# A change to a kernel

A Trainium2 kernel in raw Bass. Each change is traced through the code before it is run; then its result is given, and at the end why.

## The inputs

From the reference program:

~~~python
D_MODEL = 1024
BATCH = 1
SEQ = 128
DEPTH = 2
DEC_BATCH = 1
DEC_SEQ = 128
PAST_LEN = 128
F32 = jnp.float32
GRID_W = 64
HEAD_DIM = 64
HEADS_PER_GROUP = D_MODEL // (4 * HEAD_DIM)
MIX_WIDTH = 4 * HEADS_PER_GROUP * HEAD_DIM
WIN_HEADS = HEADS_PER_GROUP
WIN_KV_HEADS = WIN_HEADS // 2
WINDOW = 128
BLOCK = 128
DIFF_HEADS = HEADS_PER_GROUP
DIFF_HALF = HEAD_DIM // 2
MLA_HEADS = HEADS_PER_GROUP
MLA_Q_RANK = 3 * D_MODEL // 16
MLA_KV_RANK = D_MODEL // 8
MLA_NOPE = HEAD_DIM
MLA_ROPE = HEAD_DIM // 2
MLA_VDIM = HEAD_DIM
NA_HEADS = HEADS_PER_GROUP
NA_ROWS = 8
NA_COLS = 16
D_FF = ((8 * D_MODEL // 3 + 127) // 128) * 128
N_EXPERTS = 8
TOP_K = 2
D_FF_EXPERT = 7 * D_MODEL // 2
ROPE_THETA = 10000.0
EPS = 1e-6
NEG_INF = -1e30
DENSE_KEY_LIMIT = 2048
Q_BLOCK = 128
IN_WIDTH = sum(IN_SIZES)
kernel_name = 'hybrid_diffusion_parallel_heads_step'
~~~

The reference program's inputs, by name, type and shape:

~~~text
x_prompt: float32 [1, 128, 1024]
x_sample: float32 [1, 128, 1024]
cache_win_k: float32 [1, 2, 2, 128, 64]
cache_win_v: float32 [1, 2, 2, 128, 64]
cache_diff_k: float32 [1, 2, 4, 128, 64]
cache_diff_v: float32 [1, 2, 4, 128, 64]
cache_mla_ckv: float32 [1, 2, 128, 128]
cache_mla_kpe: float32 [1, 2, 128, 32]
cache_na_k: float32 [1, 2, 4, 128, 64]
cache_na_v: float32 [1, 2, 4, 128, 64]
c: float32 [1, 1024]
c_ctx: float32 [1024]
w_ada: float32 [2, 1024, 6144]
b_ada: float32 [2, 6144]
norm_mix_pre: float32 [2, 1024]
norm_mix_post: float32 [2, 1024]
norm_ffn_pre: float32 [2, 1024]
norm_ffn_post: float32 [2, 1024]
w_in: float32 [2, 1024, 2400]
w_o: float32 [2, 1024, 1024]
win_sink: float32 [2, 4]
diff_lq1: float32 [2, 32]
diff_lk1: float32 [2, 32]
diff_lq2: float32 [2, 32]
diff_lk2: float32 [2, 32]
diff_subln: float32 [2, 64]
mla_q_norm: float32 [2, 192]
mla_kv_norm: float32 [2, 128]
mla_wuq: float32 [2, 192, 384]
mla_wukv: float32 [2, 128, 512]
na_rpb: float32 [2, 4, 15, 31]
ffn_w_gate: float32 [1, 1024, 2816]
ffn_w_up: float32 [1, 1024, 2816]
ffn_w_down: float32 [1, 2816, 1024]
moe_router: float32 [1, 1024, 8]
moe_w_gate: float32 [1, 8, 1024, 3584]
moe_w_up: float32 [1, 8, 1024, 3584]
moe_w_down: float32 [1, 8, 3584, 1024]
~~~

## The kernel

This version passes the check below. Parts that the changes do not touch are left out, as marked.

~~~python
import math
from contextlib import ExitStack
import numpy as np
import concourse.bass as bass
from concourse import mybir
F32 = mybir.dt.float32
F32R = mybir.dt.float32r
I32 = mybir.dt.int32
ALU = mybir.AluOpType
ACT = mybir.ActivationFunctionType
AX = mybir.AxisListType.X
P = 128
# ... lines 13 to 155 left out
def program(nc, ins, outs):
# ... lines 157 to 160 left out
    with ExitStack() as ctx:
# ... lines 162 to 199 left out
        h_hi = sb("h_hi", [P, 512], F32R)
# ... lines 201 to 244 left out
        ps = ctx.enter_context(nc.psum_tensor("ps", [P, 8, 512], F32))
# ... lines 246 to 374 left out
        def _(sp):
# ... lines 376 to 476 left out
        def _(pool):
# ... lines 478 to 639 left out
        def _(act):
# ... lines 641 to 746 left out
            def ffn():
# ... lines 748 to 750 left out
                def h_round(f):
                    act.wait_ge(f_T, f + 1)
                    act.activation(h_hi[:, :], ps[:, 0, :], ACT.Copy).then_inc(f_hi, 1)
# ... lines 754 to 785 left out
            def moe(p):
# ... lines 787 to 790 left out
                def h_round(n):
                    act.wait_ge(m_T, n + 1)
                    act.activation(h_hi[:, :], ps[:, 0, :], ACT.Copy).then_inc(m_hi, 1)
# ... lines 794 to 973 left out
        def _(dve):
# ... lines 975 to 1170 left out
            def ffn():
# ... lines 1172 to 1175 left out
                def h_rest(f):
                    dve.wait_ge(f_hi, f + 1)
                    dve.tensor_sub(h_lo[:, :], ps[:, 0, :], h_hi[:, :]).then_inc(f_lo, 1)
# ... lines 1179 to 1260 left out
            def moe(p):
# ... lines 1262 to 1266 left out
                def h_rest(n):
                    dve.wait_ge(m_hi, n + 1)
                    dve.tensor_sub(h_lo[:, :], ps[:, 0, :], h_hi[:, :]).then_inc(m_lo, 1)
# ... lines 1270 to 1470 left out
        def _(pe):
# ... lines 1472 to 1719 left out
                    last = pe.transpose(o_T(s)[:, k // 4, cols(k % 4, P)], xn[:, s, cols(k, P)], ident())
                last.then_inc(oT, 1)
            def out_projection(l):
                out_T(l, 0)
                for n in OUT_ADA[l]:
                    ada(l, n)
                for j in range(2):
                    for s in range(2):
                        if j == 0:
                            pe.wait_ge(o_hi, 2 * l + s + 1)
                            pe.wait_ge(o_lo, 2 * l + s + 1)
                        for h in range(2):
                            last = products_of(s, wo_u(l, j) + h, [(ps[:, 2 + 2 * s + j, :], *xcols(s, 4 * h + k), cols(k, 512),
                                                                    h == 0 and k == 0, h == 1 and k == 3) for k in range(4)])
                            if j == s == h == 0:
                                out_T(l, 1)
                        if s == 0:
                            last.then_inc(y_mm0, 1)
                        if j == s == 0:
                            pe.wait_ge(g_evac, 2 * l + 1)
                            columns(l, 4)
                ada(l, 22 - 2 * l)
                norm_T(l, 1, 0)
                ada(l, 23 - 2 * l)
                for n in (22, 23) if l else (4, 5, 6, 7):
                    ada(1, n)
            def dense():
                def gate_up(t, c, up):
                    products(t, c, [(ps[:, 6 + s, 256 * up:256 * up + 256], *xcols(s, k), cols(k, 256), k == 0, k == KT - 1)
                                    for s in range(2) for k in range(KT)])
                def hidden_T(f):
                    pe.wait_ge(f_h, f + 1)
                    for s in range(2):
                        for r in range(2):
                            last = pe.transpose(ps[:, 0, cols(2 * s + r, P)], hid[:, 256 * s + P * r:256 * s + P * r + P], ident())
                    last.then_inc(f_T, 1)
                def down(t, c, f, first=False, final=False):
                    pe.wait_ge(f_hi, f + 1)
                    pe.wait_ge(f_lo, f + 1)
                    products(t, c, [(ps[:, 2 + 2 * s + n, :], h_hi[:, 256 * s + P * r:256 * s + P * r + P],
                                     h_lo[:, 256 * s + P * r:256 * s + P * r + P], slice(1024 * r + 512 * n, 1024 * r + 512 * n + 512),
                                     first and r == 0, final and r == 1)
                                    for s in range(2) for r in range(2) for n in range(2)])
                def block(c, f):
                    pe.wait_ge(f_h, f + 1)
                    gate_up(0, c, 0)
                    hidden_T(f)
                    if f == 0:
                        columns(0, 5)
                    if f == 1:
                        gate_cols(0, 1, 1)
                    if f == 3:
                        pe.wait_ge(g_evac, 2)
                        columns(1, 1)
                    gate_up(0, c + 1, 1)
                    if f == 0:
                        pe.wait_ge(row_evac, SECTIONS.index((1, 1)) + 1)
                    down(0, c + 2, f, first=f == 0)
                    if f == 8:
                        ada(1, 0)
                        ada(1, 1)
                for s in range(2):
                    if s:
                        pe.wait_ge(row_evac, SECTIONS.index((0, 5)) + 1)
                    for up in range(2):
                        products_of(s, FFN_U + up,
                                    [(ps[:, 6 + s, 256 * up:256 * up + 256], *xcols(s, k), cols(k, 256), k == 0, k == KT - 1)
                                     for k in range(KT)], None if up else lambda h: norm_ready(0, 1, s, h))
                        if s == up == 0:
                            norm_T(0, 1, 1)
                for f in range(NFF - 1):
                    block(FFN_U + 2 + 3 * f, f)
                f, c = NFF - 1, FFN_U + 3 * NFF - 1
                hidden_T(f)
                pe.wait_ge(f_hi, f + 1)
                pe.wait_ge(f_lo, f + 1)
                for s in range(2):
                    last = products_of(s, c, [(ps[:, 2 + 2 * s + n, :], h_hi[:, 256 * s + P * r:256 * s + P * r + P],
                                               h_lo[:, 256 * s + P * r:256 * s + P * r + P],
                                               slice(1024 * r + 512 * n, 1024 * r + 512 * n + 512), False, r == 1)
# ... lines 1800 to 1807 stand in the diff
                    for k in range(KT):
                        last = pe.matmul(ps[:, 2, cols(s, NE)], hT[s][:, cols(k, P)], rtr[:, k, :], start=k == 0, stop=k == KT - 1)
# ... lines 1810 to 1821 stand in the diff
                for n, pair in enumerate(((up, None), (one, up), (one, one))):
                    for s, m in enumerate(pair):
                        if m is not None:
                            last = pe.matmul(ps[:, 3, cols(n, NE)], m, mask[s], start=s == 0, stop=s == 1 or pair[1] is None)
                last.then_inc(r_pos, 1)
# ... lines 1827 to 1832 stand in the diff
                            last = pe.matmul(ps[:, 4 + k // 4, cols(k % 4, P)], hrow[s][:, cols(k, P)], pick[:, s, :] if p else pick_all[:, 0, s, :],
                                             start=s == 0, stop=s == 1)
                        if k % 4 == 3:
                            last.then_inc(m_gath, 1)
                def gathered_T(n):
                    pe.wait_ge(m_grow, 16 * n)
                    for k in range(KT):
                        last = pe.transpose(ps[:, 4 + k // 4, cols(k % 4, P)], g_row[:, cols(k, P)], ident())
                        if k % 4 == 3:
                            last.then_inc(m_gath, 1)
                def slots(half):
                    pe.wait_ge(m_pick, 2)
                    for t in range(2):
                        if half:
                            pe.transpose(ps[:, 1, cols(t, P)], pick_all[:, NE - 1, t, :], ident())
                    for e in range(4 * half, 4 * half + 4):
                        for s in range(2):
                            last = pe.matmul(ps[:, 1, 256 + 2 * e:258 + 2 * e], pick_all[:, e, s, :], slot_in[:, s, e, :], start=s == 0, stop=s == 1)
                    if half:
                        last.then_inc(m_bT, 1)
                def slot_T():
                    for t in range(2):
                        pe.transpose(ps[:, 1, cols(t, P)], pick[:, t, :], ident())
                    for t in range(2):
                        last = pe.matmul(ps[:, 1, 256:257], pickw[:, t, :], cst[:, C_ONE:C_ONE + 1], start=t == 0, stop=t == 1)
                    last.then_inc(m_bT, 1)
                def gate_up(t, c, up, x=None):
                    for h in range(2):
                        if x is not None:
                            pe.wait_ge(m_xhi, 2 * x + (h + 1))
                            pe.wait_ge(m_xlo, 2 * x + (h + 1))
                        products(t, c + h, [(ps[:, 6 + up, :], *xcols(0, 4 * h + k), cols(k, 512), h == 0 and k == 0, h == 1 and k == 3)
                                            for k in range(4)])
                def hidden_T(n):
                    pe.wait_ge(m_h, n + 2)
                    for r in range(4):
                        last = pe.transpose(ps[:, 0, cols(r, P)], hid[:, cols(r, P)], ident())
                    last.then_inc(m_T, 1)
                def down(t, c, n, first=False, final=False):
                    pe.wait_ge(m_hi, n + 1)
                    pe.wait_ge(m_lo, n + 1)
                    for h in range(2):
                        products(t, c + h, [(ps[:, 2 + q, :], h_hi[:, cols(2 * h + r, P)], h_lo[:, cols(2 * h + r, P)],
                                             slice(1024 * r + 512 * q, 1024 * r + 512 * q + 512),
                                             first and h == 0 and r == 0, final and h == 1 and r == 1)
                                            for r in range(2) for q in range(2)])
                def down_last(t, c, n):
                    pe.wait_ge(m_hi, n + 1)
                    pe.wait_ge(m_lo, n + 1)
                    for q in range(2):
                        for h in range(2):
                            pe.wait_ge(hi_done, 6 * t + (c + h + 1))
                            for r in range(2):
                                w, f = slice(1024 * r + 512 * q, 1024 * r + 512 * q + 512), cols(2 * h + r, P)
                                pe.matmul(ps[:, 2 + q, :], h_hi[:, f], split_hi(c + h, w), start=False, stop=False, skip_group_check=True)
                                last = pe.matmul(ps[:, 2 + q, :], h_lo[:, f], split_hi(c + h, w), start=False, stop=False, skip_group_check=True)
                            if q:
                                last.then_inc(hi_used, 1)
                            pe.wait_ge(lo_done, 6 * t + (c + h + 1))
                            for r in range(2):
                                w, f = slice(1024 * r + 512 * q, 1024 * r + 512 * q + 512), cols(2 * h + r, P)
                                last = pe.matmul(ps[:, 2 + q, :], h_hi[:, f], split_lo(c + h, w), start=False, stop=h == r == 1, skip_group_check=True)
                            if q:
                                last.then_inc(used, 1)
                        if q == 0:
                            last.then_inc(m_col0, 1)
                def combine_last():
                    pe.wait_ge(m_back, 1)
                    for h in range(2):
                        pe.wait_ge(m_lhi, h + 1)
                        pe.wait_ge(m_llo, h + 1)
                        for s in range(2):
                            pe.matmul(ps[:, 4 - 2 * s + h, :], back[:, s, :], y_hi[:, cols(h, 512)], start=True, stop=False)
                            last = pe.matmul(ps[:, 4 - 2 * s + h, :], back[:, s, :], y_lo[:, cols(h, 512)], start=False, stop=True)
                            if h:
                                last.then_inc(m_c, 1)
                def combine(e):
                    pe.wait_ge(m_y0, e + 8)
                    pe.wait_ge(m_y1, e + 1)
                    pe.wait_ge(m_back, e + 2)
# ... lines 1913 to 2053 left out
~~~

## The check

Each version is built for the chip and then run in the instruction-level simulator with its race detector on. The run must end, and the outputs must be finite and agree with the reference within bounds. A version can fail by a data race, a semaphore race, a deadlock, NaN or inf, wrong values, a read of memory that it has not written, or a refusal by the build. The simulator fills memory that was never written with NaN and refuses most reads of bytes that still belong to an earlier tile.

## Change 1, to the kernel above

~~~diff
--- before.py
+++ after.py
@@ -1800,8 +1800,12 @@
                                               for r in range(2) for n in range(2)])
                     if s == 0:
                         last.then_inc(y_mm0, 1)
+            def warm(n):
+                for _ in range(n):
+                    pe.matmul(ps[:, 3, P:512], h_hi[:, 0:P], h_hi[:, P:512], start=True, stop=True)
             def route():
                 pe.wait_ge(in_rtr, 16)
+                warm(3)
                 for s in range(2):
                     for h in range(2):
                         pe.wait_ge(nh[h], 6 + s + 1)
@@ -1810,12 +1814,14 @@
                     if s:
                         last.then_inc(r_mm, 1)
                     else:
+                        warm(2)
                         norm_T(1, 1, 1)
                         columns(1, 5)
                     for k in range(KT):
                         last = pe.transpose(ps[:, 4 * s + k // 4, cols(k % 4, P)], hT[s][:, cols(k, P)], ident())
                     last.then_inc(r_rowT, 1)
                 gate_cols(1, 1, 6)
+                warm(3)
                 pe.wait_ge(r_diff, 1)
                 up, one = cst[:, C_UP:C_UP + P], cst[:, C_ONE:C_ONE + P]
                 mask = [rt[:, 5, cols(s, NE)] for s in range(2)]
@@ -1827,6 +1833,8 @@
             def moe(p):
                 b = MOE_U + 42 * NE * p
                 def gather(n):
+                    if p == 0:
+                        warm(5)
                     pe.wait_ge(m_pick, n + 3 if p else 1)
                     for k in range(KT):
                         for s in range(2):
~~~

### Trace

1. The diff, hunk by hunk.
   - Hunk 1 defines `warm(n)`: n matmuls into `ps[:, 3, P:512]`, bank 3, columns 128 to 511. They read `h_hi[:, 0:P]` and `h_hi[:, P:512]`. `route` gains `warm(3)` after the `in_rtr` wait.
   - Hunk 2 adds `warm(2)` after the s = 0 router matmuls and `warm(3)` before the `r_diff` wait.
   - Hunk 3 adds `warm(5)` in `gather` for p == 0, before the `m_pick` wait.
   - No semaphore is added or moved.

2. Operand legality. The stationary slice is [128, 128] and the moving slice [128, 384], both F32R in SBUF. The output is 384 fp32, 1536 bytes, from byte 512 to byte 2048, so it ends exactly at the 2 KiB bank boundary. Each matmul has `start=True, stop=True`, a complete group. This closes without a fault.

3. Is `h_hi` written before the first warm? ACT's ffn `h_round(f)` writes all of `[P, 512]` and increments `f_hi`. The last dense block executes `pe.wait_ge(f_hi, f + 1)` with f = NFF - 1. `route` belongs to layer 1, as its `norm_T(1, 1, 1)` and `gate_cols(1, 1, 6)` show. The call site is left out, but that order means the bytes are written and already waited for on PE.

4. Could the next `h_hi` write overtake a warm read? ACT's moe `h_round(0)` waits for `m_T >= 1`. That increment hangs on the last transpose of `hidden_T(0)`, later on PE than gather's warms. The Trainium skill's TensorE page says MATMULs start and complete in program order, so `m_T` covers these reads.

5. Does the first `warm(3)` overwrite a live projection result? `out_projection(1)` puts s = 0 in banks 2 and 3, s = 1 in banks 4 and 5. It then runs `norm_T(1, 1, 0)`. The body is left out; by name it transposes the normalised s = 0 rows, which would depend on both halves of that output, bank 3 included. No printed line contradicts this. The banks used by `ada`, `columns` and `gate_cols` are not printed, so nothing is charged to them.

6. `warm(2)` follows the s = 0 logits in `ps[:, 2, 0:8]`. `r_mm` is incremented only for s = 1, and the warms use bank 3. The row transposes go to banks 0, 1, 4 and 5. DVE or ACT work on those does not meet bank 3.

7. `warm(3)` before `r_diff` precedes the position matmuls in `ps[:, 3, cols(n, NE)]`, columns 0 to 23. It clears bank bits, but each n begins with `start=s == 0`: n = 0 has one matmul, n = 1 and n = 2 have two. Their sums are unaffected, and PE order puts these warms before them. Values stay right.

8. After the third n, `last.then_inc(r_pos, 1)` releases the reader of the positions. That is the last line of `route`. In `moe(0)`, the first expert needs its gathered rows. `gather(0)` supplies them, while `slots` wants `m_pick >= 2`. Before the change, `gather(0)` began with `pe.wait_ge(m_pick, 1)`. Picks are computed from positions in bank 3, so that wait kept PE idle until the reader had read the positions that they need. What follows `r_pos` now?

9. `warm(5)` is issued ahead of the `m_pick` wait. In the PE queue the order is therefore: position matmuls, `r_pos` +1, later five writes to bank 3 columns 128 to 511, then the `m_pick` wait. The consumer, VectorE or ScalarE since only these can read PSUM, starts reading columns 0 to 23 on the same `r_pos`. No semaphore orders that read against the five warms. `m_pick` comes only after the reads that the picks need, and PE waits for it only after the warms.

10. Do disjoint columns save it? The bytes differ, so position values are not overwritten by address. The PSUM page states the hazard per bank × quadrant: a TensorE write together with a VectorE or ScalarE access raises `PSUM_COLLISION` even at disjoint columns. All 128 partitions are touched by the warms, so every quadrant of bank 3 is shared. Five 384-column matmuls take several hundred ns even warm, and the reader wakes at their beginning. The overlap is likely on the natural schedule. The reader's own line is left out, but the positions have no route out except such a PSUM read.

11. Remaining place: later writes to bank 3 by `down` with q = 1 come in PE order after the warms, with `first` starting the group. `gather` writes banks 4 and 5. No count changes, so no deadlock appears.

12. Weighing: initialisation, values and semaphore counts hold. The finding is `warm(5)` against the position read released by `r_pos`, unordered accesses by two engines to bank 3. The forecast is a PSUM bank conflict reported as a data race. The main uncertainty is the unprinted reader and call site.

Verdict before the run: it fails with a data race (chance of passing: 27 in 100).

### Result

The version failed with a data race.

~~~text
PsumBankConflict: PSUM bank conflict (core 0): DVE READ(ps) and the earlier PE WRITE(ps) both use PSUM bank 3, partitions 0-31, and nothing orders them: the earlier instruction is PE instruction #2839 and engine DVE is only synchronized with PE instructions through #2834.
Prior Instruction I-7730 :  PE Matmult out=[dt.float32@ps_set+1664:[[4096, 128], [1, 384]]] in=[dt.float32r@h_hi_set+128:[[512, 128], [1, 384]], dt.float32r@h_hi_set:[[512, 128], [1, 128]]] start_tensor_calc=True stop_tensor_calc=True tile_size=(128, 128) tile_position=(0, 0) 
Current Instruction I-3536 : DVE TensorScalarPtr wait:S[rt_pos]>=1 out=[dt.float32@region_set+9072:[[11904, 128], [1, 8]]] in=[dt.float32@ps_set+1536:[[4096, 128], [1, 8]], 1, dt.float32@region_set+9040:[[11904, 128], [1, 8]]] op0=AluOpType.add reverse0=False op1=AluOpType.mult reverse1=False apply_transpose=False is_tensor_scalar_addr=False is_scalar_tensor_tensor=True is_tensor_tensor_scan=False negate_second_output=False 
~~~

## Trying a fix

Steps 9 and 10 found it: offset 1664 is bank 3, column 128; offset 1536 is column 0. PE #2839 is the fifth `warm(5)` matmul, while DVE, released by `r_pos`, is ordered only through #2834, the last position matmul. The five need another bank with finished readers.

~~~diff
--- before.py
+++ after.py
@@ -1801,7 +1801,7 @@
                     if s == 0:
                         last.then_inc(y_mm0, 1)
-            def warm(n):
+            def warm(n, b=3):
                 for _ in range(n):
-                    pe.matmul(ps[:, 3, P:512], h_hi[:, 0:P], h_hi[:, P:512], start=True, stop=True)
+                    pe.matmul(ps[:, b, P:512], h_hi[:, 0:P], h_hi[:, P:512], start=True, stop=True)
             def route():
                 pe.wait_ge(in_rtr, 16)
@@ -1835,5 +1835,5 @@
                 def gather(n):
                     if p == 0:
-                        warm(5)
+                        warm(5, 7)
                     pe.wait_ge(m_pick, n + 3 if p else 1)
                     for k in range(KT):
~~~

The five matmuls stay before the `m_pick` wait but leave bank 3, so the position reads no longer meet them. Bank 7 is next written by `gate_up` with a fresh start. Likely its earlier readers, including any of `norm_T`, are finished by the `nh` waits in `route`. The risk is an unprinted later reader of bank 7. No count changes, and the `route` warms stay in bank 3, before the position matmuls. Chance of passing: 82 in 100.

The patched version passed the check.

The run confirms that, with the five matmuls in bank 7, the check finds neither this conflict nor another; the patched version was not run on a chip. The patch cures the fault: it removes the shared bank, adds no wait and keeps every warm matmul, still ahead of the `m_pick` wait. That bank 7's earlier readers finish by the `nh` waits was a guess at left-out lines; the pass does not prove that reason.

## Why change 1 failed

The rule that decides the case is in the Trainium skill's PSUM page: accesses by two engines must be ordered per bank and 32-partition quadrant, not per address. Before the change, no warm matmul stood between the `r_pos` increment and the `m_pick` wait.

A chip could be harmed (not run): the page says such an overlap raises `PSUM_COLLISION`, mostly returns wrong data to the colliding reader, and occurs at disjoint columns too.

The trace in hindsight. Steps 8 to 10 decided it. Steps 8 and 10 inferred from left-out lines that `gather` follows `route` and that the reader exists; the message settles the reader as DVE and shows the conflicting warm write. Steps 3 and 5 rested on the unprinted call site and `norm_T` body; the patched version keeps the warms of `route` in bank 3 and passes, so the check reports no fault there.

To carry over. When matmuls, filler or not, are added after a semaphore increment that releases a PSUM reader, compare their bank and quadrants with the reader's, not their columns. Where they share a bank and a quadrant, look for a wait that orders them behind that read.
